# A change to a kernel

A Trainium2 kernel in Tile. Each change is traced through the code before it is run; then its result is given, and at the end why.

## The inputs

From the reference program:

~~~python
D_MODEL = 1024
BATCH = 1
SEQ = 1024
DEPTH = 1
MIX_WIDTH = D_MODEL
POOL_WIDTH = MIX_WIDTH // 2
POOL_WINDOWS = (2, 4, 8, 16)
N_POOL_GROUPS = len(POOL_WINDOWS)
POOL_GROUP_DIM = POOL_WIDTH // N_POOL_GROUPS
RET_WIDTH = MIX_WIDTH - POOL_WIDTH
RET_HEADS = 4
RET_HEAD_DIM = RET_WIDTH // RET_HEADS
RET_CHUNK = 128
ROPE_BASE = 10000.0
IN_WIDTH = POOL_WIDTH + 4 * RET_WIDTH
D_FF = 2816
EPS = 1e-6
kernel_name = "macaron_pool_retention_hybrid"
_drawn_inputs = setup_inputs
def setup_inputs(seed: int = 0) -> dict:
    key = jax.random.key(seed)
    ks = jax.random.split(key, 20)
    f32 = jnp.float32
    def nrm(k, shape, fan_in):
        return jax.random.normal(k, shape, f32) * (fan_in ** -0.5)
    def gain(k, shape):
        return 1.0 + 0.05 * jax.random.normal(k, shape, f32)
    L = DEPTH
    return {
        "x": jax.random.normal(ks[0], (BATCH, SEQ, D_MODEL), f32),
        "ffn1_norm": gain(ks[1], (L, D_MODEL)),
        "ffn1_w1": nrm(ks[2], (L, D_MODEL, D_FF), D_MODEL),
        "ffn1_w3": nrm(ks[3], (L, D_MODEL, D_FF), D_MODEL),
        "ffn1_w2": nrm(ks[4], (L, D_FF, D_MODEL), D_FF),
        "mix_norm": gain(ks[5], (L, D_MODEL)),
        "w_in": nrm(ks[6], (L, D_MODEL, IN_WIDTH), D_MODEL),
        "pool_w": nrm(ks[7], (L, N_POOL_GROUPS, POOL_GROUP_DIM, POOL_GROUP_DIM), POOL_GROUP_DIM),
        "pool_scale": gain(ks[8], (L, POOL_WIDTH)),
        "ret_norm": gain(ks[9], (L, RET_WIDTH)),
        "w_out": nrm(ks[10], (L, MIX_WIDTH, D_MODEL), MIX_WIDTH),
        "ffn2_norm": gain(ks[11], (L, D_MODEL)),
        "ffn2_w1": nrm(ks[12], (L, D_MODEL, D_FF), D_MODEL),
        "ffn2_w3": nrm(ks[13], (L, D_MODEL, D_FF), D_MODEL),
        "ffn2_w2": nrm(ks[14], (L, D_FF, D_MODEL), D_FF),
        "final_norm": gain(ks[15], (D_MODEL,)),
    }
def setup_inputs(seed=0):
    import zlib
    import numpy as np
    out = dict(_drawn_inputs(seed))
    spreads = {}
    factors = {'ret_norm': 3.411, 'ffn2_norm': 3.474}
    for name, (base, spread) in spreads.items():
        noise = np.random.default_rng([zlib.crc32(name.encode()), seed]).standard_normal(out[name].shape)
        drawn = base * np.exp(spread * noise) if base else spread * noise
        out[name] = __import__('jax').numpy.asarray(drawn.astype(out[name].dtype))
    for name, factor in factors.items():
        out[name] = (out[name] * factor).astype(out[name].dtype)
    return out
~~~

## The kernel

This version passes the check below.

~~~python
from contextlib import ExitStack
from itertools import chain
import concourse.bass as bass
import concourse.tile as tile
from concourse import mybir
from concourse._compat import with_exitstack
F32 = mybir.dt.float32
F32R = mybir.dt.float32r
AF = mybir.ActivationFunctionType
ALU = mybir.AluOpType
PSUM = bass.MemoryType.PSUM
DRAM = bass.MemoryType.DRAM
P = 128
T = 1024
D = 1024
FF = 2816
NK = D // P
NF = FF // P
HT = 512
EPS = 1e-6
HEADS = 4
WINDOWS = (2, 4, 8, 16)
CHUNKS = [list(range(a, b)) for a, b in ((0, 4), (4, 10), (10, 16), (16, 22))]
U = 512
PAD = 16
@with_exitstack
def block(ctx, tc, a):
    nc = tc.nc
    const = ctx.enter_context(tc.tile_pool(name="const", bufs=1))
    wp = ctx.enter_context(tc.tile_pool(name="wp", bufs=3))
    up = ctx.enter_context(tc.tile_pool(name="up", bufs=1))
    rp = ctx.enter_context(tc.tile_pool(name="rp", bufs=1))
    pp = ctx.enter_context(tc.tile_pool(name="pp", bufs=8, space=PSUM))
    dp = ctx.enter_context(tc.tile_pool(name="dp", bufs=1, space=DRAM))
    ones = const.tile([P, P], F32R, name="ones")
    raw = wp.tile([P, U], F32, name="raw", tag="raw")
    nc.vector.memset(raw[:, :P], 1.0)
    nc.scalar.copy(ones, raw[:, :P])
    cols = const.tile([P, 40], F32, name="cols")
    g_ffn1, g_mix, g_ffn2, g_fin = (cols[:, 8 * i:8 * i + 8] for i in range(4))
    g_ret, s_pool = cols[:, 32:36], cols[:, 36:40]
    invc = const.tile([P, 16], F32, name="invc")
    def ps(n=HT):
        t = pp.tile([P, HT], F32, name="ps", tag="ps")
        return t[:, :n]
    def split(src, hi, lo, lo_eng=None):
        nc.scalar.copy(hi, src)
        (lo_eng or nc.vector).tensor_tensor(out=lo, in0=src, in1=hi.bitcast(F32), op=ALU.subtract)
    early = {}
    def fetch(*key, into=None):
        if key not in early:
            raw = wp.tile([P, U], F32, name="raw", tag="raw")
            nc.sync.dma_start(out=raw, in_=a[key[0]][key[1:]])
            early[key] = into or tuple(wp.tile([P, U], F32R, name="w" + p, tag="w" + p) for p in "hl")
            split(raw, *early[key])
    def unit(*key, then=None):
        fetch(*key)
        if then:
            fetch(*then)
        return early.pop(key)
    def mm3(out, l, r, start, stop):
        (lh, ll), (rh, rl) = l, r
        nc.tensor.matmul(out, lh, rh, start=start, stop=False)
        nc.tensor.matmul(out, ll, rh, start=False, stop=False)
        nc.tensor.matmul(out, lh, rl, start=False, stop=stop)
    def cut(pair, *idx):
        return tuple(x[idx] for x in pair)
    def halves(n=2):
        return [slice(i * T // n, (i + 1) * T // n) for i in range(n)]
    HV = halves()
    class Norm:
        def __init__(self, tmp):
            self.tmp = tmp
            self.r = rp.tile([P, T], F32, name="r", tag="r")
        def add(self, x, sl, first):
            if first:
                nc.scalar.activation(self.r[:, sl], x, AF.Square)
                return
            sq = self.tmp.tile([P, HT], F32, name="sq", tag="t0", bufs=2)[:, :sl.stop - sl.start]
            nc.scalar.activation(sq, x, AF.Square)
            nc.vector.tensor_tensor(out=self.r[:, sl], in0=self.r[:, sl], in1=sq, op=ALU.add)
        def finish(self, sl, tmp=None):
            r = self.r[:, sl]
            s = (tmp or self.tmp).tile([P, HT], F32, name="rs", tag="t1", bufs=2)[:, :sl.stop - sl.start]
            for _ in rstd(r, D, r, s):
                pass
    def rstd(sq, n, r, s, eng=nc.vector):
        w = r.shape[-1]
        def t(tag, dt=F32):
            return rp.tile([P, HT], dt, name=tag, tag=tag)[:, :w]
        hi, lo = t("n0", F32R), t("n1", F32R)
        split(sq, hi, lo)
        yield
        o = ps(w)
        nc.tensor.matmul(o, ones, hi, start=True, stop=False)
        nc.tensor.matmul(o, ones, lo, start=False, stop=True)
        v = t("n2")
        nc.vector.tensor_scalar(out=v, in0=o, scalar1=1.0 / n, scalar2=EPS, op0=ALU.mult, op1=ALU.add)
        nc.scalar.activation(r, v, AF.Abs_reciprocal_sqrt)
        eng.tensor_tensor(out=s, in0=r, in1=r, op=ALU.mult)
        eng.tensor_tensor(out=s, in0=s, in1=v, op=ALU.mult)
        eng.tensor_scalar(out=s, in0=s, scalar1=-0.5, scalar2=1.5, op0=ALU.mult, op1=ALU.add)
        eng.tensor_tensor(out=r, in0=r, in1=s, op=ALU.mult)
    def u_tile(k, pool=up):
        return tuple(pool.tile([P, T], F32R, name=f"u{p}{k}", tag=f"u{p}{k}") for p in "hl")
    def scale_split(x, gain, hi, lo):
        nc.scalar.activation(hi, x, AF.Copy, scale=gain)
        nc.vector.scalar_tensor_tensor(
            out=lo, in0=x, scalar=gain, in1=hi.bitcast(F32), op0=ALU.mult, op1=ALU.subtract
        )
    def ffn(pool, x, u, r, w13, w2, norm, done, feed=None, after=None, last=False):
        keys, at, per = [], 0, U // P
        for fbs in CHUNKS:
            keys += [(w13, fb, w, kk) for fb in fbs for kk in range(2) for w in range(2)]
            keys += [(w2, at + i) for i in range(NK * len(fbs) // per)]
            at += NK * len(fbs) // per
        follow = dict(zip(keys, keys[1:] + [after]))
        def weights(*key):
            return unit(*key, then=follow[key])
        if feed:
            fetch(*keys[0])
            feed(0)
            follow[keys[0]] = None
        at = 0
        for ci, fbs in enumerate(CHUNKS):
            final = last and ci == len(CHUNKS) - 1
            g = {}
            for i, fb in enumerate(fbs):
                if last and i < 4:
                    g[fb] = u_tile(i)
                else:
                    g[fb] = tuple(pool.tile([P, T], F32R, name=f"g{p}{i}", tag=f"g{p}{i}") for p in "hl")
                acc = [[ps() for _ in HV] for _ in range(2)]
                for kk in range(2):
                    for w in range(2):
                        wu = weights(w13, fb, w, kk)
                        for k in range(4):
                            kb = 4 * kk + k
                            if feed and ci == i == w == 0 and kb < NK - 1:
                                feed(kb + 1)
                            st = cut(wu, slice(None), slice(k * P, k * P + P))
                            for h, sl in enumerate(HV):
                                mm3(acc[w][h], st, cut(u[kb], slice(None), sl), kb == 0, kb == NK - 1)
                    if norm:
                        norm.pop(0)()
                for h, sl in enumerate(HV):
                    s = pool.tile([P, HT], F32, name="s", tag="t0", bufs=2)
                    b = pool.tile([P, HT], F32, name="b", tag="t1", bufs=2)
                    nc.vector.tensor_tensor(out=s, in0=acc[0][h], in1=r[:, sl], op=ALU.mult)
                    nc.scalar.activation(s, s, AF.Silu)
                    nc.vector.tensor_tensor(out=b, in0=acc[1][h], in1=r[:, sl], op=ALU.mult)
                    nc.gpsimd.tensor_tensor(out=b, in0=s, in1=b, op=ALU.mult)
                    split(b, *cut(g[fb], slice(None), sl))
            tiles = [(d, fb) for d in range(NK) for fb in fbs]
            kept = {}
            def down(i):
                if i in kept:
                    return kept[i]
                if not final:
                    return weights(w2, at + i)
                if i < 3:
                    return unit(w2, at + i, then=(w2, at + i + 1) if i < 2 else None)
                if i % 2:
                    kept["u"] = u_tile(*[(4,), (5,), (6,), (7,), (0, ux)][(i - 3) // 2])
                fetch(w2, at + i, into=cut(kept["u"], slice(None), slice((i - 3) % 2 * U, (i - 3) % 2 * U + U)))
                kept[i] = unit(w2, at + i)
                return kept[i]
            runs = [[HV[0]], [slice(512, 768)], [slice(768, 1024)]] if final else [HV]
            for ri, sls in enumerate(runs):
                for i, (d, fb) in enumerate(tiles):
                    if i % per == 0:
                        wu = down(i // per)
                    if fb == fbs[0]:
                        acc = [ps(sl.stop - sl.start) for sl in sls]
                    st = cut(wu, slice(None), slice(i % per * P, i % per * P + P))
                    for o, sl in zip(acc, sls):
                        mm3(o, st, cut(g[fb], slice(None), sl), fb == fbs[0], fb == fbs[-1])
                    if fb != fbs[-1]:
                        continue
                    for o, sl in zip(acc, sls):
                        nc.vector.scalar_tensor_tensor(
                            out=x[d][:, sl], in0=o, scalar=0.5, in1=x[d][:, sl], op0=ALU.mult, op1=ALU.add
                        )
                        if ci == len(CHUNKS) - 1:
                            done(d, sl)
                    if final and (ri > 0 and d == 3 or d == NK - 1 and ri == len(runs) - 1):
                        done(None, runs[ri - 1 if d == 3 else ri][0])
            at += NK * len(fbs) // per
    h_dram = dp.tile([NK, P, T], F32, name="h_dram", tag="h_dram")
    f1 = tc.tile_pool(name="f1", bufs=1, reuse_waits="tile")
    pool = f1.__enter__()
    x = [pool.tile([P, T], F32, name=f"x{k}", tag=f"x{k}") for k in range(NK)]
    u = [u_tile(k) for k in range(NK)]
    n1 = Norm(pool)
    nc.scalar.dma_start(out=cols, in_=a["cols"])
    nc.scalar.dma_start(out=invc, in_=a["invc"])
    nc.sync.dma_start(out=x[0][:, HV[0]], in_=a["x"][0, :, HV[0]])
    def feed1(k):
        if k == 0:
            nc.sync.dma_start(out=x[0][:, HV[1]], in_=a["x"][0, :, HV[1]])
        for n in range(1, 3) if k == 0 else (2 * k + 1, 2 * k + 2):
            if n < NK:
                nc.sync.dma_start(out=x[n], in_=a["x"][n])
        for sl in HV:
            scale_split(x[k][:, sl], g_ffn1[:, k:k + 1], u[k][0][:, sl], u[k][1][:, sl])
    def norm1():
        for k in range(NK):
            for sl in HV:
                n1.add(x[k][:, sl], sl, k == 0)
        n1.finish(HV[0])
    um = []
    nm = [None]
    def done1(d, sl):
        if not um:
            um.extend(u_tile(k) for k in range(NK))
            nm[0] = Norm(pool)
        nc.gpsimd.dma_start(out=h_dram[d, :, sl], in_=x[d][:, sl])
        scale_split(x[d][:, sl], g_mix[:, d:d + 1], um[d][0][:, sl], um[d][1][:, sl])
        nm[0].add(x[d][:, sl], sl, d == 0)
    ffn(pool, x, u, n1.r, "f1_w13", "f1_w2", [norm1, lambda: n1.finish(HV[1])], done1, feed1, ("w_t", 3, 0))
    f1.__exit__(None, None, None)
    u, r = um, nm[0].r
    cr = tc.tile_pool(name="cr", bufs=1, reuse_waits="tile", side="right")
    cpool = cr.__enter__()
    ma = tc.tile_pool(name="ma", bufs=1, reuse_waits="tile")
    pool = ma.__enter__()
    cat = [None] * 8
    cosr = pool.tile([P, T], F32, name="cosr")
    sinr = pool.tile([P, T], F32, name="sinr")
    rcol = const.tile([P, NK], F32, name="rcol")
    r_dram = dp.tile([1, T], F32, name="r_dram", tag="r_dram")
    blks = [("w_t", b, kk) for b in (3, 2, 1, 0, 4, 8, 12, 5, 9, 13, 6, 10, 14, 7, 11, 15) for kk in range(2)]
    follow = dict(zip(blks, blks[1:] + [("w_o", 0, 1)]))
    follow["w_t", 12, 1] = ("w_v", 0, 0)
    follow["w_t", 14, 1] = ("w_v", 1, 0)
    def proj(blk, evac, late=None):
        acc = [ps() for _ in HV]
        for kk in range(2):
            wu = unit("w_t", blk, kk, then=follow["w_t", blk, kk])
            for k in range(4):
                kb = 4 * kk + k
                st = cut(wu, slice(None), slice(k * P, k * P + P))
                for h, sl in enumerate(HV):
                    mm3(acc[h], st, cut(u[kb], slice(None), sl), kb == 0, kb == NK - 1)
                if kb == 3 and late:
                    late()
                if kb < NK - 1:
                    yield
        for h, sl in enumerate(HV):
            evac(sl, acc[h])
        yield
    def run(gen, n=None):
        while n is None or n > 0:
            if next(gen, run) is run:
                return
            n = None if n is None else n - 1
    def proj_v(pair):
        vh = pool.tile([P, NK, 256], F32R, name="vh", tag="vh")
        vl = pool.tile([P, NK, 256], F32R, name="vl", tag="vl")
        for t0 in (0, 4):
            acc = [ps(256) for _ in range(4)]
            for q in range(4):
                last = ("w_t", 5 + 2 * pair, 0) if t0 else ("w_v", pair, 0)
                wu = unit("w_v", pair, q, then=("w_v", pair, q + 1) if q < 3 else last)
                for kb in (2 * q, 2 * q + 1):
                    rhs = cut(wu, slice(None), slice(kb % 2 * 256, kb % 2 * 256 + 256))
                    for i, o in enumerate(acc):
                        tb = t0 + i
                        mm3(o, cut(u[kb], slice(None), slice(tb * P, tb * P + P)), rhs, kb == 0, kb == NK - 1)
            for i, o in enumerate(acc):
                tb = t0 + i
                scale_split(o, rcol[:, tb:tb + 1], vh[:, tb], vl[:, tb])
        return vh, vl
    def rope(name):
        n = 2 if name == "q" else 1
        w, bufs = (HT, 3) if name == "q" else (T, 2)
        out = [
            tuple(pool.tile([P, w], F32R, name=name + p, tag=name + p, bufs=bufs) for p in "hl") for _ in range(n)
        ]
        todo = []
        def evac(sl, o):
            e = pool.tile([P, HT], F32, name="e", tag="e", bufs=2)
            f = pool.tile([P, HT], F32, name="f", tag="t1", bufs=2)
            nc.vector.tensor_tensor(out=e, in0=o, in1=cosr[:, sl], op=ALU.mult)
            nc.scalar.copy(f[0:64], o[64:128])
            nc.scalar.copy(f[64:128], o[0:64])
            nc.gpsimd.tensor_tensor(out=f, in0=f, in1=sinr[:, sl], op=ALU.mult)
            nc.gpsimd.tensor_tensor(out=e, in0=e, in1=f, op=ALU.add)
            todo.append((e, cut(out[0], slice(None), sl) if n == 1 else out[sl.start // HT]))
        def late():
            for e, pair in todo:
                split(e, *pair)
        return out, evac, late
    def gate():
        sg = pool.tile([P, T], F32, name="sg", tag="sg", bufs=2)
        def evac(sl, o):
            nc.vector.tensor_tensor(out=sg[:, sl], in0=o, in1=r[:, sl], op=ALU.mult)
            nc.scalar.activation(sg[:, sl], sg[:, sl], AF.Silu)
        return sg, evac
    acc, parts, decs = {}, {}, {}
    def scores(hd, h, j):
        if hd not in decs:
            decs[hd] = pool.tile([P, T], F32, name="dec", tag="dec", bufs=1)
            nc.sync.dma_start(out=decs[hd], in_=a["decay"][hd])
        q, k = qs[hd][h], ks[hd][0]
        at = max(0, j * P - h * HT)
        n, off = HT - at, h * HT + at - j * P
        s = ps(n)
        mm3(s, cut(k, slice(None), slice(j * P, j * P + P)), cut(q, slice(None), slice(at, HT)), True, True)
        e = pool.tile([P, HT], F32, name="p", tag="t0", bufs=2)[:, :n]
        ph = pool.tile([P, HT], F32R, name="ph", tag="ph", bufs=2)[:, :n]
        pl = pool.tile([P, HT], F32R, name="pl", tag="pl", bufs=2)[:, :n]
        nc.vector.tensor_tensor(out=e, in0=s, in1=decs[hd][:, off:off + n], op=ALU.mult)
        split(e, ph, pl)
        parts[hd, h, j] = (ph, pl), at
    def values(hd, h, j):
        if j == 0:
            acc[hd, h] = ps()
        p, at = parts.pop((hd, h, j))
        vs = slice(hd % 2 * P, hd % 2 * P + P)
        mm3(acc[hd, h][:, at:], cut(vs_of[hd // 2], slice(None), j, vs), p, j == 0, j == 4 * h + 3)
    def close(hd, h):
        if h == 0:
            if hd == HEADS - 1:
                cat[4 + hd] = u_tile(7)
            else:
                cat[4 + hd] = tuple(cpool.tile([P, T], F32R, name=f"c{p}{hd}") for p in "hl")
        sl, o = HV[h], acc.pop((hd, h))
        eng = nc.vector if hd == HEADS - 1 and h else nc.gpsimd
        sq, y, ro = (pool.tile([P, HT], F32, name=n, tag=n, bufs=1) for n in ("sq", "y", "ro"))
        nc.scalar.activation(sq, o, AF.Square)
        nc.vector.scalar_tensor_tensor(
            out=y, in0=o, scalar=g_ret[:, hd:hd + 1], in1=sgs[hd][:, sl], op0=ALU.mult, op1=ALU.mult
        )
        yield from rstd(sq, P, ro, sq, eng)
        eng.tensor_tensor(out=y, in0=y, in1=ro, op=ALU.mult)
        yield
        split(y, *cut(cat[4 + hd], slice(None), sl))
    pool_dram = dp.tile([4, P, T], F32, name="pool_dram", tag="pool_dram")
    wpu = unit("pool_w")
    def pool_in(gi):
        w = WINDOWS[gi]
        t = pool.tile([P, PAD + T], F32, name="pu", tag="vh")
        nc.vector.memset(t[:, 0:PAD], 0.0)
        out = []
        def evac(sl, o):
            nc.vector.tensor_tensor(out=t[:, PAD + sl.start:PAD + sl.stop], in0=o, in1=r[:, sl], op=ALU.mult)
            if sl is not HV[-1]:
                return
            cur, step = t, 1
            for lv in range(gi + 1):
                nxt = pool.tile([P, PAD + T], F32, name="pw", tag=("vl", "dec")[lv % 2])
                lo = 2 << lv
                nc.vector.tensor_tensor(
                    out=nxt[:, lo:], in0=cur[:, lo:], in1=cur[:, lo - step:PAD + T - step], op=ALU.add
                )
                cur, step = nxt, step * 2
            x, s = t[:, PAD:], cur[:, PAD:]
            nc.vector.tensor_tensor(out=s[:, :w], in0=s[:, :w], in1=invc[:, :w], op=ALU.mult)
            nc.vector.tensor_tensor(out=x[:, :w], in0=s[:, :w], in1=x[:, :w], op=ALU.subtract)
            nc.vector.scalar_tensor_tensor(
                out=x[:, w:], in0=s[:, w:], scalar=1.0 / w, in1=x[:, w:], op0=ALU.mult, op1=ALU.subtract
            )
            hi, lo = tuple(pool.tile([P, T], F32R, name="e" + p, tag="k" + p, bufs=2) for p in "hl")
            split(x, hi, lo)
            out.extend((hi, lo))
        return out, evac
    def pool_out(gi, e):
        for h, sl in enumerate(HV):
            o = ps()
            mm3(o, cut(wpu, slice(None), slice(gi * P, gi * P + P)), cut(e, slice(None), sl), True, True)
            s = pool.tile([P, HT], F32, name="po", tag="t0", bufs=2)
            nc.scalar.activation(s, o, AF.Copy, scale=s_pool[:, gi:gi + 1])
            nc.gpsimd.dma_start(out=pool_dram[gi, :, sl], in_=s)
    es = {}
    begun = []
    for n, gi in enumerate((3, 2, 1, 0)):
        es[gi], ev = pool_in(gi)
        begun.append(proj(gi, ev))
        run(begun[-1], NK - 1)
        if n < 2:
            nm[0].finish(HV[n], pool)
        if n > 0:
            run(chain(*begun))
            begun = []
        if n == 1:
            nc.sync.dma_start(out=cosr, in_=a["cos"])
            nc.sync.dma_start(out=sinr, in_=a["sin"])
            nc.gpsimd.tensor_tensor(out=cosr, in0=cosr, in1=r, op=ALU.mult)
            nc.gpsimd.tensor_tensor(out=sinr, in0=sinr, in1=r, op=ALU.mult)
            nc.sync.dma_start(out=r_dram, in_=r[0:1, :])
            nc.sync.dma_start(out=rcol, in_=r_dram.rearrange("o (c p) -> p (o c)", p=P))
    qs, ks, sgs, vs_of = {}, {}, {}, {}
    def heads_proj(hd):
        qs[hd], eq, late = rope("q")
        yield from proj(4 + hd, eq)
        ks[hd], ek, late_k = rope("k")
        yield from proj(8 + hd, ek, late)
        sgs[hd], eg = gate()
        yield from proj(12 + hd, eg, late_k)
    first = heads_proj(0)
    pool_out(3, es[3])
    run(first, NK)
    pool_out(2, es[2])
    run(first, NK)
    pool_out(1, es[1])
    run(first)
    vs_of[0] = proj_v(0)
    pool_out(0, es[0])
    wo = {}
    def w_out(d, kbs, then=None):
        if d not in wo:
            wo[d] = [ps() for _ in HV], {}
        acc, wus = wo[d]
        for kb in kbs:
            if kb // 4 != wus.get("at"):
                wus["at"], wus["w"] = kb // 4, unit("w_o", d, kb // 4, then=then if kb == kbs[-1] else None)
            st = cut(wus["w"], slice(None), slice(kb % 4 * P, kb % 4 * P + P))
            first = not wus.get("begun")
            wus["begun"] = True
            for h, sl in enumerate(HV):
                mm3(acc[h], st, cut(cat[kb], slice(None), sl), first, kb == kbs[-1] and kb == order[-1])
            yield
        wus.pop("at")
    order = (4, 5, 0, 1, 2, 3, 6, 7)
    def pool_back():
        for gi in range(4):
            cat[gi] = u_tile(gi)
            for sl in HV:
                raw = wp.tile([P, U], F32, name="raw", tag="raw")
                nc.sync.dma_start(out=raw, in_=pool_dram[gi, :, sl])
                split(raw, cat[gi][0][:, sl], cat[gi][1][:, sl])
                yield
    steps = [(hd, h, j) for hd in range(HEADS) for h in range(2) for j in range(4 * (h + 1))]
    closing = []
    scores(*steps[0])
    for i, (hd, h, j) in enumerate(steps):
        if h == j == 0:
            if hd < 3:
                fill = heads_proj(hd + 1)
            else:
                back = pool_back()
                fill = chain(*(w_out(d, kbs) for kbs in (order[:2], order[2:7]) for d in range(2)))
        if i + 1 < len(steps):
            scores(*steps[i + 1])
        run(fill, 2 if hd < 3 else 1)
        if hd == 3:
            run(back, 2)
        values(hd, h, j)
        closing = [(due + 2, c) if due == i and not run(c, 1) else (due, c) for due, c in closing]
        if j == 4 * h + 3:
            closing = [(i + 2, close(hd, h))] + [c for c in closing if c[0] > i]
            run(closing[0][1], 1)
            if h:
                run(fill)
                if hd == 1:
                    vs_of[1] = proj_v(1)
    fill = w_out(2, order[:7])
    for _, c in reversed(closing):
        run(fill, 3)
        run(c)
    run(fill)
    ma.__exit__(None, None, None)
    ux = ctx.enter_context(tc.tile_pool(name="ux", bufs=1, reuse_waits="tile"))
    f2 = ctx.enter_context(tc.tile_pool(name="f2", bufs=1, reuse_waits="tile"))
    y = [f2.tile([P, 2, T], F32, name=f"y{k}", tag=f"y{k}") for k in range(NK // 2)]
    x = [y[k // 2][:, k % 2] for k in range(NK)]
    for k in range(NK):
        nc.gpsimd.dma_start(out=x[k], in_=h_dram[k])
    u = [u_tile(k, up if 4 <= k < 7 else ux) for k in range(NK)]
    n2 = Norm(f2)
    for d in range(NK):
        run(w_out(d, order[7:] if d < 3 else order, ("f2_w13", 0, 0, 0) if d == NK - 1 else None))
        for h, sl in enumerate(HV):
            nc.vector.tensor_tensor(out=x[d][:, sl], in0=wo[d][0][h], in1=x[d][:, sl], op=ALU.add)
            scale_split(x[d][:, sl], g_ffn2[:, d:d + 1], u[d][0][:, sl], u[d][1][:, sl])
            n2.add(x[d][:, sl], sl, d == 0)
    cr.__exit__(None, None, None)
    pool = ctx.enter_context(tc.tile_pool(name="f3", bufs=1, reuse_waits="tile", side="right"))
    nf = [None]
    def done2(d, sl):
        if nf[0] is None:
            nf[0] = Norm(pool)
        if d is not None:
            nf[0].add(x[d][:, sl], sl, d == 0)
            return
        nf[0].finish(sl)
        for k in range(NK):
            nc.vector.scalar_tensor_tensor(
                out=x[k][:, sl], in0=x[k][:, sl], scalar=g_fin[:, k:k + 1], in1=nf[0].r[:, sl],
                op0=ALU.mult, op1=ALU.mult,
            )
            if k % 2:
                nc.sync.dma_start(out=a["out"][k - 1:k + 1, :, sl].rearrange("k p t -> p k t"), in_=y[k // 2][:, :, sl])
    ffn(pool, x, u, n2.r, "f2_w13", "f2_w2", [lambda sl=sl: n2.finish(sl) for sl in HV], done2, last=True)
def _tables(np):
    f = np.float32
    half = 64
    inv = f(1.0) / (f(10000.0) ** (np.arange(0, P, 2, dtype=f) / f(P)))
    ang = np.arange(T, dtype=f)[:, None] * inv[None, :]
    cos, sin = np.cos(ang).astype(f).T, np.sin(ang).astype(f).T
    cos2 = np.concatenate([cos, cos], 0)
    sin2 = np.concatenate([-sin, sin], 0)
    lg = np.log1p(-np.exp2(f(-5.0) - np.arange(HEADS, dtype=f))).astype(f).astype(np.float64)
    rel = np.arange(T)[None, :] - np.arange(P)[:, None]
    dec = np.exp(lg[:, None, None] * np.maximum(rel, 0)[None]) * (rel >= 0)[None] * float(P) ** -0.5
    invc = np.tile((1.0 / np.arange(1, 17)).astype(f)[None], (P, 1))
    return cos2, sin2, dec.astype(f), invc
def _arrange(np, i):
    c = np.ascontiguousarray
    def lhs(w):
        k, n = w.shape
        return c(w.reshape(2, 4, P, n // P, P).transpose(3, 0, 2, 1, 4).reshape(n // P, 2, P, U))
    def w13(w1, w3):
        return c(np.stack([lhs(w1), lhs(w3)], 1))
    def w2(w):
        b = w.reshape(NF, P, NK, P)
        out = []
        for fbs in CHUNKS:
            t = b[fbs].transpose(2, 0, 1, 3).reshape(-1, P, P)
            out.append(t.reshape(-1, 4, P, P).transpose(0, 2, 1, 3).reshape(-1, P, U))
        return c(np.concatenate(out, 0))
    w_in = i["w_in"][0]
    pool, q, k, v, g = (w_in[:, 512 * j:512 * j + 512] for j in range(5))
    wt = np.concatenate([lhs(pool), lhs(q), lhs(k), lhs(g)], 0)
    wv = v.reshape(4, 2, P, 2, 256).transpose(3, 0, 2, 1, 4).reshape(2, 4, P, U)
    colv = lambda z: z.reshape(-1, P).T
    cols = np.concatenate(
        [colv(i[n]) for n in ("ffn1_norm", "mix_norm", "ffn2_norm", "final_norm", "ret_norm", "pool_scale")], 1
    )
    cos2, sin2, dec, invc = _tables(np)
    return {
        "x": c(i["x"][0].T.reshape(NK, P, T)),
        "cols": c(cols),
        "f1_w13": w13(i["ffn1_w1"][0], i["ffn1_w3"][0]),
        "f1_w2": w2(i["ffn1_w2"][0]),
        "w_t": c(wt),
        "w_v": c(wv),
        "pool_w": c(i["pool_w"][0].transpose(1, 0, 2).reshape(P, 512)),
        "w_o": lhs(i["w_out"][0]),
        "f2_w13": w13(i["ffn2_w1"][0], i["ffn2_w3"][0]),
        "f2_w2": w2(i["ffn2_w2"][0]),
        "cos": c(cos2),
        "sin": c(sin2),
        "decay": c(dec),
        "invc": c(invc),
    }
def kernel(**inputs):
    import numpy as np
    import concourse.bacc as bacc
    from concourse.bass_utils import run_bass_kernel_spmd
    arrays = _arrange(np, {n: np.asarray(v) for n, v in inputs.items()})
    nc = bacc.Bacc("TRN2", target_bir_lowering=False, num_devices=1)
    args = {
        n: nc.dram_tensor(f"in_{n}", v.shape, mybir.dt.from_np(v.dtype), kind="ExternalInput").ap()
        for n, v in arrays.items()
    }
    args["out"] = nc.dram_tensor("out_y", (NK, P, T), F32, kind="ExternalOutput").ap()
    with tile.TileContext(nc) as tc:
        block(tc, args)
    r = run_bass_kernel_spmd(nc, [{f"in_{n}": v for n, v in arrays.items()}], core_ids=[0])
    y = r.results[0]["out_y"]
    return np.ascontiguousarray(y.reshape(D, T).T).reshape(1, T, D)
~~~

## The check

Each version is built for the chip and then run in the instruction-level simulator with its race detector on. The run must end, and the outputs must be finite and agree with the reference within bounds. A version can fail by a data race, a semaphore race, a deadlock, NaN or inf, wrong values, a read of memory that it has not written, or a refusal by the build. The simulator fills memory that was never written with NaN and refuses most reads of bytes that still belong to an earlier tile. Tile gives a tile its slot at its first write; tiles of one tag take their slots in the order in which the code first writes them, while other ready work may be reordered; a deadlock over slots is found when the kernel is built.

## Change 1, to the kernel above

~~~diff
--- before.py
+++ after.py
@@ -80,21 +80,20 @@
             nc.scalar.activation(sq, x, AF.Square)
             nc.vector.tensor_tensor(out=self.r[:, sl], in0=self.r[:, sl], in1=sq, op=ALU.add)
         def finish(self, sl, tmp=None):
-            r = self.r[:, sl]
-            s = (tmp or self.tmp).tile([P, HT], F32, name="rs", tag="t1", bufs=2)[:, :sl.stop - sl.start]
-            for _ in rstd(r, D, r, s):
+            for _ in rstd(self.r[:, sl], D, tmp or self.tmp):
                 pass
-    def rstd(sq, n, r, s, eng=nc.vector):
+    def rstd(r, n, pool, eng=nc.vector):
         w = r.shape[-1]
         def t(tag, dt=F32):
             return rp.tile([P, HT], dt, name=tag, tag=tag)[:, :w]
         hi, lo = t("n0", F32R), t("n1", F32R)
-        split(sq, hi, lo)
+        split(r, hi, lo)
         yield
         o = ps(w)
         nc.tensor.matmul(o, ones, hi, start=True, stop=False)
         nc.tensor.matmul(o, ones, lo, start=False, stop=True)
         v = t("n2")
+        s = pool.tile([P, HT], F32, name="rs", tag="t1", bufs=2)[:, :w]
         nc.vector.tensor_scalar(out=v, in0=o, scalar1=1.0 / n, scalar2=EPS, op0=ALU.mult, op1=ALU.add)
         nc.scalar.activation(r, v, AF.Abs_reciprocal_sqrt)
         eng.tensor_tensor(out=s, in0=r, in1=r, op=ALU.mult)
@@ -138,6 +137,8 @@
                             kb = 4 * kk + k
                             if feed and ci == i == w == 0 and kb < NK - 1:
                                 feed(kb + 1)
+                                if kb in (1, 2):
+                                    fetch(*keys[kb])
                             st = cut(wu, slice(None), slice(k * P, k * P + P))
                             for h, sl in enumerate(HV):
                                 mm3(acc[w][h], st, cut(u[kb], slice(None), sl), kb == 0, kb == NK - 1)
@@ -198,9 +199,8 @@
     def feed1(k):
         if k == 0:
             nc.sync.dma_start(out=x[0][:, HV[1]], in_=a["x"][0, :, HV[1]])
-        for n in range(1, 3) if k == 0 else (2 * k + 1, 2 * k + 2):
-            if n < NK:
-                nc.sync.dma_start(out=x[n], in_=a["x"][n])
+        for n in range(1 if k == 0 else k + 2, min(k + 3, NK)):
+            nc.sync.dma_start(out=x[n], in_=a["x"][n])
         for sl in HV:
             scale_split(x[k][:, sl], g_ffn1[:, k:k + 1], u[k][0][:, sl], u[k][1][:, sl])
     def norm1():
@@ -242,7 +242,7 @@
                 st = cut(wu, slice(None), slice(k * P, k * P + P))
                 for h, sl in enumerate(HV):
                     mm3(acc[h], st, cut(u[kb], slice(None), sl), kb == 0, kb == NK - 1)
-                if kb == 3 and late:
+                if kb == 5 and late:
                     late()
                 if kb < NK - 1:
                     yield
@@ -327,12 +327,12 @@
                 cat[4 + hd] = tuple(cpool.tile([P, T], F32R, name=f"c{p}{hd}") for p in "hl")
         sl, o = HV[h], acc.pop((hd, h))
         eng = nc.vector if hd == HEADS - 1 and h else nc.gpsimd
-        sq, y, ro = (pool.tile([P, HT], F32, name=n, tag=n, bufs=1) for n in ("sq", "y", "ro"))
-        nc.scalar.activation(sq, o, AF.Square)
+        y, ro = (pool.tile([P, HT], F32, name=n, tag=n, bufs=b) for n, b in (("y", 2), ("ro", 1)))
+        nc.scalar.activation(ro, o, AF.Square)
         nc.vector.scalar_tensor_tensor(
             out=y, in0=o, scalar=g_ret[:, hd:hd + 1], in1=sgs[hd][:, sl], op0=ALU.mult, op1=ALU.mult
         )
-        yield from rstd(sq, P, ro, sq, eng)
+        yield from rstd(ro, P, pool, eng)
         eng.tensor_tensor(out=y, in0=y, in1=ro, op=ALU.mult)
         yield
         split(y, *cut(cat[4 + hd], slice(None), sl))
@@ -408,21 +408,23 @@
     vs_of[0] = proj_v(0)
     pool_out(0, es[0])
     wo = {}
-    def w_out(d, kbs, then=None):
-        if d not in wo:
-            wo[d] = [ps() for _ in HV], {}
-        acc, wus = wo[d]
+    early_kb, rest = (4, 5), (0, 1, 2, 3, 6)
+    calls = [(d, kbs) for kbs in (early_kb, rest) for d in range(2)]
+    calls += [(d, range(7)) for d in (2, 3)] + [(d, (7,)) for d in range(4)] + [(d, range(NK)) for d in range(4, NK)]
+    plan = [("w_o", d, n) for d, kbs in calls for n in dict.fromkeys(kb // 4 for kb in kbs)] + [("f2_w13", 0, 0, 0)]
+    def w_out(d, kbs):
+        begun = d in wo
+        if not begun:
+            wo[d] = [ps() for _ in HV]
+        at = None
         for kb in kbs:
-            if kb // 4 != wus.get("at"):
-                wus["at"], wus["w"] = kb // 4, unit("w_o", d, kb // 4, then=then if kb == kbs[-1] else None)
-            st = cut(wus["w"], slice(None), slice(kb % 4 * P, kb % 4 * P + P))
-            first = not wus.get("begun")
-            wus["begun"] = True
+            if kb // 4 != at:
+                at, wu = kb // 4, unit(*plan.pop(0), then=plan[0])
+            st = cut(wu, slice(None), slice(kb % 4 * P, kb % 4 * P + P))
             for h, sl in enumerate(HV):
-                mm3(acc[h], st, cut(cat[kb], slice(None), sl), first, kb == kbs[-1] and kb == order[-1])
+                mm3(wo[d][h], st, cut(cat[kb], slice(None), sl), not begun, kb == NK - 1)
+            begun = True
             yield
-        wus.pop("at")
-    order = (4, 5, 0, 1, 2, 3, 6, 7)
     def pool_back():
         for gi in range(4):
             cat[gi] = u_tile(gi)
@@ -440,14 +442,14 @@
                 fill = heads_proj(hd + 1)
             else:
                 back = pool_back()
-                fill = chain(*(w_out(d, kbs) for kbs in (order[:2], order[2:7]) for d in range(2)))
+                fill = chain(*(w_out(*call) for call in calls[:4]))
         if i + 1 < len(steps):
             scores(*steps[i + 1])
+        if hd == 3:
+            run(back, 1)
         run(fill, 2 if hd < 3 else 1)
-        if hd == 3:
-            run(back, 2)
         values(hd, h, j)
-        closing = [(due + 2, c) if due == i and not run(c, 1) else (due, c) for due, c in closing]
+        closing = [(due + (3 if hd < 3 else 4), c) if due == i and not run(c, 1) else (due, c) for due, c in closing]
         if j == 4 * h + 3:
             closing = [(i + 2, close(hd, h))] + [c for c in closing if c[0] > i]
             run(closing[0][1], 1)
@@ -455,7 +457,7 @@
                 run(fill)
                 if hd == 1:
                     vs_of[1] = proj_v(1)
-    fill = w_out(2, order[:7])
+    fill = chain(w_out(*calls[4]), w_out(*calls[5]))
     for _, c in reversed(closing):
         run(fill, 3)
         run(c)
@@ -470,9 +472,9 @@
     u = [u_tile(k, up if 4 <= k < 7 else ux) for k in range(NK)]
     n2 = Norm(f2)
     for d in range(NK):
-        run(w_out(d, order[7:] if d < 3 else order, ("f2_w13", 0, 0, 0) if d == NK - 1 else None))
+        run(w_out(*calls[6 + d]))
         for h, sl in enumerate(HV):
-            nc.vector.tensor_tensor(out=x[d][:, sl], in0=wo[d][0][h], in1=x[d][:, sl], op=ALU.add)
+            nc.vector.tensor_tensor(out=x[d][:, sl], in0=wo[d][h], in1=x[d][:, sl], op=ALU.add)
             scale_split(x[d][:, sl], g_ffn2[:, d:d + 1], u[d][0][:, sl], u[d][1][:, sl])
             n2.add(x[d][:, sl], sl, d == 0)
     cr.__exit__(None, None, None)
~~~

### Trace

1. Hunks in order.
 - `rstd` takes `pool`, works in place on `r`, and allocates `s` in tag `t1`.
 - The first `ffn` fetches `keys[1]` and `keys[2]` during the feed.
 - `feed1` loads one `x[k+2]` per call.
 - `late` moves from `kb == 3` to `kb == 5`.
 - `close` drops tag `sq`, gives `y` two slots and squares into `ro`.
 - `w_out` takes its weights from `plan`.
 - In head 3 `back` runs once per step, before `fill`.
 - Closing delays become 3 or 4.
 - The tail prefills `wo[2]` and `wo[3]`; the last loop uses `calls[6 + d]`.

2. `rstd` in place. `split(r, hi, lo)` reads the squares before `activation(r, v, ...)` overwrites them, and v depends on hi and lo through the ones matmuls. Tile orders both. `s` is fully written from r before it is read. Every pool passed (f1, ma, f2, f3) uses `t1` at [P, HT] with two slots. GpSimd touches only SBUF here; `o` is read by `nc.vector`.

3. Feed. The k=0 call loads x1 and x2, k=1 loads x3, k=5 loads x7, and k=6 gives range(8, 8), which is empty. Each x[k] is loaded before `scale_split` reads it. Weight slots: keys[0], [1], [2] fill the three wh/wl slots. keys[3] is fetched when keys[2] is taken at kk=1, after keys[0]'s last matmul in code. `fetch` skips a key already in `early`, so nothing is fetched twice.

4. `late` at kb 5. Is k split before `scores` of the next head? Head 0 has 12 steps with two yields each. At step 11 `scores(*steps[12])` comes before that step's `run(fill, 2)`, so 22 yields have run: 16 for q and k, six for the gate projection. The sixth follows the kb=5 body, which contains `late()`. k is therefore written before the score matmul, with no spare yield. The q `e` tiles are also split at kb 5, before k's `evac` at kb 7 takes their two slots.

5. `close` tags. A close made at step i runs stage two at i+2 and its split at i+5 (head below 3 at step i+2) or i+6. The nearest next close is i+4. By then `ro`, n0 and n1 are finished with, so one slot serves. `y` is alive until i+5 or i+6, so two overlap: 35 with 39 gives split 41. Two slots suffice. Removing `sq` (2 KiB) pays for the extra `y`.

6. Can the filter `c[0] > i` drop an unfinished close? `run` returns None always, so an entry with due == i is advanced just before the filter. No entry is ever dropped; finished generators simply stay in the list.

7. `plan`. The calls consume (0,1), (1,1), (0,0), (0,1), (1,0), (1,1), (2,0), (2,1), (3,0), (3,1), then (0,1) to (3,1) for kb 7, then (4,0), (4,1) and on. The starred argument is evaluated before `then=plan[0]`, so `then` is the following key; the last is ("f2_w13", 0, 0, 0). The projections end with `("w_o", 0, 1)`, the plan's head. No adjacent entries are equal. `start` is true only for d's first kb, on both halves, and `stop` falls on kb 7.

8. `back` at one half per step. Fill steps 1 to 4 use kb 4 and 5. Step 5 uses cat[0] after five halves, step 6 cat[1], step 7 cat[2] (halves 5 and 6), step 8 cat[3] (halves 7 and 8); `back` runs first. Step 9 is i=44 and reads cat[6]; close(2,1) was made at 35, ran at 37 and split at 41. All writes precede their reads.

9. PSUM at the tail. `pp` has eight slots. After step 47 wo[0] and wo[1] hold four. The closing list has eight entries, oldest first when reversed. The seven finished ones each advance `fill` by three, so its 14 yields are spent before close(3,1) reaches stage two. wo[2] and wo[3] take the other four banks. Then `o = ps(w)` is a ninth tile. Is this a cycle, since kb 7 needs cat[7], which close(3,1) writes?

10. Follow it by halves. acc[3,1] itself is gone: stage one at step 47 read it. wo[0][0] needs only `cat[7]` columns 0 to 511, written by close(3,0) at step 45. Its kb 7 weights (0,1) are fetched when (3,1) is taken. Its matmuls therefore do not depend on close(3,1); only the h=1 matmuls do. The `x[0]` add then releases wo[0][0].

11. Does that add need memory held by close(3,1)? x[0] lies in f2's y0, reused from `ma`, with `reuse_waits="tile"`. If slots follow tag order, ux takes 40 KiB (five pairs of 8 KiB), so y0 is at about 40 to 48 KiB of that region. In `ma`, cosr, sinr, vh, t1, vl, dec, kh, kl come first, which puts kl there; k is free after the last scores. The close's `s` (t1, about 16 to 20) lies under u[2], and `y`/`ro` lie near 84 to 90. The load from `h_dram` runs on the gpsimd queue, while close(3,1) uses `nc.vector`. So wo[0][0] can be emptied before `o`.

12. The resolution needs the scheduler to place the d=0, h=0 matmuls and add ahead of the blocked `o` matmul. First writes of tag `ps` stay in code order, but these instructions write an already held tile, so they are other ready work that may move up. `o` then gets that bank, close(3,1) finishes, and the h=1 half follows. The pool allocator's layout is not printed, which leaves some doubt.

13. Weighing. Names, values and reads close. The riskiest place is the ninth PSUM tile at the tail. It is closed by `cut(cat[kb], slice(None), sl)`, which lets half 0 finish without close(3,1). The forecast is a pass, with a slot deadlock as the chief alternative.

Verdict before the run: it passes the check (chance of passing: 66 in 100).

### Result

The version deadlocked.

~~~text
DeadlockException: Deadlock detected!
Tile ps_7883 (needed by I-7884, InstMatmult from kernel.py::93) is waiting for a slot of tag 'ps' (without tag= or offset=, a tile's tag is its name) of pool 'pp' (bufs=8); all of that tag's slots are held by ps_7429, ps_7430, ps_7498, ps_7499, ps_7771, ps_7772, ps_7827, ps_7828.
Tile wh_7979 (needed by I-7981, InstTensorCopy from kernel.py::47) is waiting for a slot of tag 'wh' (without tag= or offset=, a tile's tag is its name) of pool 'wp' (bufs=3); all of that tag's slots are held by wh_7861, wh_7935, wh_7955.
Tile raw_8057 (needed by I-8058, InstDMACopy from kernel.py::53) is waiting for a slot of tag 'raw' (without tag= or offset=, a tile's tag is its name) of pool 'wp' (bufs=3); all of that tag's slots are held by raw_7977, raw_8001, raw_8027.
If the tiles on a line above must be live at the same time, raise bufs= for their tag or give some of them another tag.
  line 561, in kernel: with tile.TileContext(nc) as tc:
~~~

## Trying a fix

Step 9 found it: `ps_7883` is the ninth tile, `o` of close(3,1), and the eight holders ps_7429 to ps_7828 are `wo[0]` to `wo[3]`. `wh_7979` and `raw_8057` queue behind it. The build refutes the rescue in steps 10 to 12. `o` must come before `wo[3]`.

~~~diff
--- before.py
+++ after.py
@@ -458,9 +458,9 @@
                 if hd == 1:
                     vs_of[1] = proj_v(1)
-    fill = chain(w_out(*calls[4]), w_out(*calls[5]))
+    fill = w_out(*calls[4])
     for _, c in reversed(closing):
         run(fill, 3)
         run(c)
-    run(fill)
+    run(w_out(*calls[5]))
     ma.__exit__(None, None, None)
     ux = ctx.enter_context(tc.tile_pool(name="ux", bufs=1, reuse_waits="tile"))
~~~

When `o` is first written, `wo[0]` to `wo[2]` hold six banks, so it is the seventh tile. `wo[3]` then takes the eighth bank and the one that `o` leaves, which needs no kb 7 work. The closing loop offers 24 advances for the seven yields of `wo[2]`, and `plan` keeps its order. The remaining risk is a fault behind this one, in the f2 reuse or in the values. Chance of passing: 88 in 100.

The patched version read memory that it had not written, or went out of bounds.

~~~text
RuntimeError: Attempt to read data for sbuf tensor x7_89 (id: 17) accessed memory that's uninitialized
~~~

### A second try, on top of the first

The deadlock is gone, so the first cause held. The build now ends, and a fault that it hid shows. The message names `x7_89`, the tile `x[7]` of pool `f1`. `ffn` runs `norm.pop(0)()` after the two `w` passes of kk=0. That first entry is `norm1`, which squares all eight tiles. By then only feed(0) to feed(4) have been called. The changed `feed1` loads `x[k + 2]`, so feed(4) reaches x6, and x7 is loaded by feed(5) at kb 4, in kk=1. The Square of x7 therefore precedes its load in code. The old loop loaded x7 at feed(3). The new `range` set it off; step 3 of the trace checked only `scale_split`. The repair must load x7 by feed(4). Starting one tile further ahead keeps one load per later call and leaves the norm's place alone.

~~~diff
--- before.py
+++ after.py
@@ -200,5 +200,5 @@
         if k == 0:
             nc.sync.dma_start(out=x[0][:, HV[1]], in_=a["x"][0, :, HV[1]])
-        for n in range(1 if k == 0 else k + 2, min(k + 3, NK)):
+        for n in range(1 if k == 0 else k + 3, min(k + 4, NK)):
             nc.sync.dma_start(out=x[n], in_=a["x"][n])
         for sl in HV:
~~~

feed(0) now loads x1 to x3, feed(1) to feed(4) load x4 to x7, and the later ranges are empty. Each tile is loaded once, before `scale_split` and `norm1` read it. The x tiles have slots of their own, so no slot count changes. What may still fail is code past this early stop, such as the in-place `rstd` or the closing order, whose recount shows no fault. Chance of passing: 88 in 100.

The patched version passed the check.

The run confirms both orders: `o` before `wo[3]`, and x7 loaded before `norm1`; it was not run on a chip. The patch cures both faults for the check. It gives up filling `wo[3]` ahead of `o`. Finished entries still stay in `closing`, a place to tidy. "The repair must load x7 by feed(4)" is too strong: calling `norm1` after the feed would also do. "keeps one load per later call" holds for feed(1) to feed(4) only.

## Why change 1 failed

The first rule is Tile's: one tag's slots go out in code order, and one returns only after its holder's last access. Before the change `fill = w_out(2, order[:7])` left two banks free, so `o` fitted. The second is that a tile's load has to stand in code before each reader, and `norm1` reads them all after kk=0. The old `feed1` had loaded the last tile at feed(3).

On a chip. The build stops while the instructions are being ordered, so no program exists and nothing reaches a chip.

The trace in hindsight. Steps 6 and 9 reached the entries that stay in `closing`, the 14 spent yields and the ninth tile; recounted, they hold. The error lies in steps 11 to 13, which build on step 10. Step 11 ended "So wo[0][0] can be emptied before `o`", on an assumed `ma`/`f2` layout. Step 12 assumed a scheduler choice and admitted the doubt, and step 13 still closed the case on the split into halves alone.

Step 10 showed that the first-half kb 7 matmuls do not read what `close(3, 1)` writes. A slot also waits for the add into `x[0]`, whose tile belongs to a pool opened after `ma` closes. The escape needed later-coded work to pass a blocked first write, and no printed line guarantees that. What held the first-half accumulators is not pinned by the message.

Step 6 let the finished generators "simply stay in the list". Each still triggered `run(fill, 3)`, so a `fill` that included `wo[3]` was spent before `o`. In the patched version they still stay, but `fill` holds only `wo[2]`.

Step 3 checked the loads against `scale_split` alone. `x` has a second reader in the same stretch of code, `norm1`, which `norm.pop(0)()` calls at the end of kk=0. Listing every reader of `x[k]` before delaying its load would have shown the second fault, which the deadlock then hid. Step 13's "Names, values and reads close" was therefore false as well.

To carry over. When a change prefetches more accumulators around a deferred generator, count the tag's tiles that are still held at the first write of that generator's own tile, and add that tile. To place that write, count every trip of the loop that drives the generator, finished entries included. If the sum passes `bufs` and any of the holders' last uses come later in code or need that generator's output, do not rely on the scheduler freeing one early. When a change delays a load, find every reader of the tile, callbacks included, and place the load before the first.
